# A change to a kernel

A Trainium2 kernel in raw Bass. Each change is traced through the code before it is run; then its result is given, and at the end why.

## The inputs

From the reference program:

~~~python
D_MODEL = 1024
BATCH = 1
SEQ = 256
DEPTH = 1
CHUNK = 64
D_MIX = D_MODEL
GM_GROUPS = 8
GM_GROUP_DIM = 64
GM_WIDTH = GM_GROUPS * GM_GROUP_DIM
GM_BLOCK = 128
DN_HEADS = 4
DN_HEAD_DIM = 128
DN_WIDTH = DN_HEADS * DN_HEAD_DIM
DN_CONV = 4
D_IN = 2 * GM_WIDTH + 4 * DN_WIDTH + 2 * DN_HEADS
D_FF = 2816
EPS = 1e-6
MEM_LEN = 256
FFN_RES_WEIGHT = 0.5
CONV_A_WIDTH = D_MODEL
CONV_A_K = 3
SSM_D_INNER = 2 * D_MODEL
SSM_HEAD_DIM = 64
SSM_HEADS = SSM_D_INNER // SSM_HEAD_DIM
SSM_GROUPS = 4
SSM_STATE = 128
SSM_CONV_K = 4
SSM_CHUNK = 128
SSM_CONV_CH = SSM_D_INNER + 2 * SSM_GROUPS * SSM_STATE
XATTN_HEADS = 4
XATTN_HEAD_DIM = D_MODEL // XATTN_HEADS
XATTN_SCALE = 1.0 / math.sqrt(XATTN_HEAD_DIM)
IN_SIZES = (CONV_A_WIDTH, CONV_A_WIDTH, CONV_A_WIDTH,
            SSM_D_INNER, SSM_CONV_CH, SSM_HEADS,
            D_MODEL, D_MODEL)
D_IN_PROJ = sum(IN_SIZES)
IN_SPLITS = tuple(int(v) for v in np.cumsum(IN_SIZES)[:-1])
_drawn_inputs = setup_inputs
def setup_inputs(seed=0):
    out = dict(first_inputs(seed))
    for name, value in second_inputs(seed + 1).items():
        if name != "x":
            out[name + "_2"] = value
    return out
def setup_inputs(seed=0):
    import zlib
    import numpy as np
    out = dict(_drawn_inputs(seed))
    spreads = {}
    factors = {'gm_ln_g': 2.677,
     'gm_ln_b': 6.944,
     'ffn1_norm_2': 5.396,
     'mix_norm_2': 2.768,
     'ssm_conv_b_2': 4.702,
     'ssm_d_2': 64.0,
     'ssm_norm_2': 19.15,
     'xattn_norm_2': 8.0,
     'mem_norm_2': 8.0,
     'ffn2_norm_2': 21.521,
     'final_norm_2': 7.933}
    for name, (base, spread) in spreads.items():
        noise = np.random.default_rng([zlib.crc32(name.encode()), seed]).standard_normal(out[name].shape)
        drawn = base * np.exp(spread * noise) if base else spread * noise
        out[name] = __import__('jax').numpy.asarray(drawn.astype(out[name].dtype))
    for name, factor in factors.items():
        out[name] = (out[name] * factor).astype(out[name].dtype)
    return out
~~~

## The kernel

This version passes the check below. Parts that the changes do not touch are left out, as marked.

~~~python
from contextlib import ExitStack
import numpy as np
import concourse.bass as bass
from concourse import mybir
F32 = mybir.dt.float32
F32R = mybir.dt.float32r
BF16 = mybir.dt.bfloat16
ALU = mybir.AluOpType
ACT = mybir.ActivationFunctionType
P = 128
T = 256
NT = T // P
D = 1024
KD = D // P
DFF = 2816
KFF = DFF // P
CH = 256
NCH = DFF // CH
RING = 4
# ... lines 20 to 30 left out
FIRST_HI, FIRST_LO, FIRST_XLO = 7, (3, 3), 6
SOLVE_LEVELS = [2 ** i for i in range(7)]
KTS = [(0, 1, 2, 3), (4, 5, 6, 7), (8, 9, 10, 11), (12, 13, 14, 15), (16, 17, 18, 19), (20, 21)]
DOWN = [(KTS[1], 1, "P4"), (KTS[2], 0, None), (KTS[0], 0, "P6"), (KTS[3], 0, None),
        (KTS[1], 0, "P3"), (KTS[4], 0, None), (KTS[1], 0, "P7"), (KTS[5], 0, None),
        (KTS[0], 0, "P1"), (KTS[0], 1, "P2"), (KTS[2], 1, None), ((12, 13), 1, None),
        (KTS[0], 1, "P5"), ((14, 15), 1, None), (KTS[4], 1, None), (KTS[5], 1, None)]
ADDED_TO_SLOT = [n for n, (_, _, product) in enumerate(DOWN) if product in ("P3", "P7", "P1", "P5")]
# ... lines 39 to 42 left out
def plan_stream():
    units, count = {}, [0]
    full = [(0, 1, 2, 3), (4, 5, 6, 7)]
    def add(name, granules=full):
        units[name] = Unit(name, granules, count[0])
        count[0] += len(granules)
    def add_ffn(f):
        add(f"ffn{f}.up0")
        for c in range(1, NCH):
            add(f"ffn{f}.up{c}", [tuple(range(KD))] * 2)
        for j in range(len(DOWN) // 2):
            add(f"ffn{f}.down{j}", [kts for kts, _, _ in DOWN[2 * j:2 * j + 2]])
# ... lines 55 to 69 left out
    add("m2.mix_b", second)
    for name in ("k0", "k1", "q0", "q1"):
        add("xa." + name, [tuple(range(KD))] * 2)
    for name in ("v0", "v1"):
        add("xa." + name)
    add("xa.o_a", first)
    add("xa.o_b", second)
    add_ffn(3)
    return units
B_FFN0, B_MIX1, B_FFN1, B_FFN2, B_MIX2, B_XA, B_FFN3, B_OUT = range(8)
FFN_NORM = (B_FFN0, B_FFN1, B_FFN2, B_FFN3)
class Signals:
    def __init__(self, nc, ctx):
        self.nc, self.ctx, self.made = nc, ctx, {}
    def __getitem__(self, name):
        if name not in self.made:
            self.made[name] = self.ctx.enter_context(self.nc.semaphore(name))
# ... lines 87 to 92 stand in the diff
    def sb(name, shape, dt=F32):
        size = int(np.prod(shape[1:])) * {BF16: 2, mybir.dt.uint8: 1}.get(dt, 4)
        at = place[0]
        place[0] += size + 31 & ~31
        return nc.alloc_sbuf_tensor_at(name, shape, dt, offset=at)
    ident = sb("ident", [P, P])
    up_to = sb("up_to", [P, P])
    ones = sb("ones", [P, P])
    gain = sb("gain", [P, 7, KD])
    dn_gain = sb("dn_gain", [P, 1])
    ss = sb("ss", [P, NT, 2])
    ssg = sb("ssg", [P, NT, 2])
    ms = sb("ms", [P, NT])
    msg = sb("msg", [P, NT])
    rstd = sb("rstd", [P, NT])
    half_rstd = sb("half_rstd", [P, NT])
    minus_half_rstd = sb("minus_half_rstd", [P, NT])
# ... lines 110 to 136 left out
    raw = sb("raw", [P, RING, SLOT])
    whi = sb("whi", [P, RING, SLOT], F32R)
    wlo = sb("wlo", [P, RING, SLOT], F32R)
# ... lines 140 to 146 left out
    hid_hi = cell("hid_hi", 0, [P, KFF, T], F32R)
    hid_lo = cell("hid_lo", 6, [P, KFF, T], F32R)
    gate_act = cell("gate_act", 12, [P, NT, CH])
    norm_row = cell("norm_row", 13, [P, T])
    norm_diag = cell("norm_diag", 13, [P, NT, P], plus=1024)
    low_parts = [cell(f"low_parts{j}", 12 + j, [P, 2, T], plus=2048) for j in range(2)]
    x_gained = cell("x_gained", 14, [P, NT, D])
    x_gains = cell("x_gains", 14, [P, KD + KD * T])
    first_gain, x_first = x_gains[:, 0:KD], x_gains[:, KD:KD + KD * T].rearrange("p (k t) -> p k t", k=KD)
    forms = cell("forms", 14, [P, KD, T])
    form_hi = cell("form_hi", 19, [P, KD, T], F32R)
    form_lo = [cell(f"form_lo{j}", n, [P, 4, T], F32R) for j, n in enumerate((16, 22))]
    gfinal_row = cell("gfinal_row", 23, [P, D])
    gfinal2_row = cell("gfinal2_row", 23, [P, D])
    assert scratch + 24 * CELL <= 229344, scratch
    acc = nc.alloc_psum_tensor("acc", [P, 4, 512], F32)
    work = nc.alloc_psum_tensor("work", [P, 4, 512], F32)
    def sem(name):
        return ctx.enter_context(nc.semaphore(name))
    x_loaded = sem("x_loaded")
# ... lines 167 to 173 stand in the diff
    xhi_done, xlo_done = sem("xhi_done"), sem("xlo_done")
    sq_done, squares = sem("sq_done"), sem("squares")
    pool_chain = sem("pool_chain")
    rstd_ready = sem("rstd_ready")
    half_const = sem("half_const")
    silu_done, h_done = sem("silu_done"), sem("h_done")
    ffn_low, joined, rowed, first_done = sem("ffn_low"), sem("joined"), sem("rowed"), sem("first_done")
    hidhi_done, hidlo_done = sem("hidhi_done"), sem("hidlo_done")
    forms_made, forms_rounded = sem("forms_made"), sem("forms_rounded")
    products_added = sem("products_added")
    added_to_slot = {0: sem("added_to_slot0"), 2: sem("added_to_slot2")}
    final_rows_loaded = sem("final_rows_loaded")
    final_gained, gained_squared, x_rescaled = sem("final_gained"), sem("gained_squared"), sem("x_rescaled")
    out_stored = sem("out_stored")
    S = Signals(nc, ctx)
# ... lines 189 to 196 stand in the diff
        kts = u.granules[i]
        return buf[:, (u.g + i) % RING, 0:len(kts) * u.n].rearrange("p (k n) -> p k n", n=u.n)
    def pair(q):
        return [acc[:, 2 * q + t, :] for t in range(NT)]
    def load(sp, u, i, tile, it=None):
        g = u.g + i
        if g >= RING:
            wait_lo(sp, g - RING, it)
        kt0, n = u.granules[i][0] * u.n, len(u.granules[i]) * u.n
        sp.dma_start(raw[:, g % RING, 0:n], tile[:, kt0:kt0 + n]).then_inc(raw_ready[g % RING], 16)
    KT = 512
    def first_piece(buf, granule, kts):
        return buf[:, granule, kts[0] * KT:(kts[-1] + 1) * KT]
    def load_first(sp, granule, kts, tile, signal, at=None):
        at = 4 * granule * KT if at is None else at
        sp.dma_start(first_piece(raw, granule, kts), tile[:, at + kts[0] * KT:at + (kts[-1] + 1) * KT]).then_inc(signal, 16)
    def split_hi_first(act, granule, kts, loaded, count, signal):
        act.wait_ge(loaded, count)
        act.activation(first_piece(whi, granule, kts), first_piece(raw, granule, kts), ACT.Copy).then_inc(signal, 1)
    def split_lo_first(eng, granule, kts, ready, signal):
        eng.wait_ge(*ready)
        eng.tensor_tensor(first_piece(wlo, granule, kts), first_piece(raw, granule, kts),
                          first_piece(whi, granule, kts).bitcast(F32), ALU.subtract).then_inc(signal, 1)
    def round_first(act, kt):
        act.activation(xT_hi[:, kt, :], x_first[:, kt, :], ACT.Copy, scale=first_gain[:, kt:kt + 1]).then_inc(xhi_done, 1)
    def rest_first(dve, kt):
        dve.wait_ge(xhi_done, kt + 1)
        dve.scalar_tensor_tensor(out=xT_lo[:, kt, :], in0=x_first[:, kt, :], scalar=first_gain[:, kt:kt + 1],
                                 in1=xT_hi[:, kt, :].bitcast(F32), op0=ALU.mult,
                                 op1=ALU.subtract).then_inc(xlo_done, 1)
    def split_hi(act, u, i, it=None):
        g = u.g + i
        so_far = sum(1 for n in added if n <= g and n % RING == g % RING)
        if g in added:
            act.wait_ge(added_to_slot[g % RING], 16 * so_far)
        else:
            wait(act, raw_ready[g % RING], 16 * (g // RING + 1 - so_far), it, 16)
        if g >= RING:
            wait(act, gran_done, g - RING + 1, it, RING)
        act.activation(granule(whi, u, i), granule(raw, u, i), ACT.Copy).then_inc(hi_ready, 1)
    def split_lo(eng, u, i, it=None):
# ... lines 238 to 244 stand in the diff
        kts = u.granules[i]
        for j, kt in enumerate(kts):
            kt -= k0
            for t in range(NT):
                first, last = start and j == 0, stop and j == len(kts) - 1
                mm = triple(pe, banks[t][:, 0:u.n], xhi, xlo, kt, t, hi[:, j, :], lo[:, j, :], first, last)
            if after_k is not None and j in after_k:
                after_k[j]()
        mm.then_inc(gran_done, 1)
    def triple(pe, to, xhi, xlo, kt, t, hi, lo, first, last):
        tok = slice(t * P, (t + 1) * P)
        pe.matmul(to, xhi[:, kt, tok], hi, start=first, stop=False)
        pe.matmul(to, xhi[:, kt, tok], lo, start=False, stop=False)
        return pe.matmul(to, xlo[:, kt, tok], hi, start=False, stop=last)
    PIECES = 2 * NCH
    WIDE_COLS = [(slice(0, P), slice(CH, CH + P)), (slice(P, CH), slice(CH + P, 2 * CH))]
    NARROW_COLS = (slice(0, P), slice(P, 2 * P))
    def both_parts(kt):
        return xT[:, kt, :, :].rearrange("p a t -> p (a t)")
    def row_block(pe, banks, cols, kt, hi, lo, first, last):
        for to, c in zip(banks, cols):
            if not last:
                pe.matmul(to, hi[:, c], both_parts(kt), start=first, stop=False)
            mm = pe.matmul(to[:, 0:T], lo[:, c], xT_hi[:, kt, :], start=False, stop=False)
            if last:
                mm = pe.matmul(to, hi[:, c], both_parts(kt), start=False, stop=True)
        return mm
    def multiply_first(pe, u):
        def ready(kt):
            pe.wait_ge(hi_ready, kt + 1)
            pe.wait_ge(xlo_done, kt + 1)
        for kt in range(6):
            i, j = divmod(kt, 4)
            hi, lo = granule(whi, u, i), granule(wlo, u, i)
            ready(kt)
# ... lines 280 to 286 stand in the diff
            if j == 3:
                mm.then_inc(gran_done, 1)
        hi, lo = granule(whi, u, 1), granule(wlo, u, 1)
# ... lines 290 to 296 stand in the diff
        mm.then_inc(gran_done, 1)
    def multiply_by_token(pe, u, xhi, xlo, banks, last_bank):
        wait_lo(pe, u.g)
        first, second = slice(0, 256), slice(256, 512)
        pieces = ((0, slice(0, 512), banks[0], False), (1, first, banks[1][:, first], False), (1, second, last_bank, True))
        for t, c, to, own in pieces:
            if own:
                pe.wait_ge(resid_done, 2 * B_OUT - 1)
            for i in range(2):
                if t == 0 and i == 1:
                    wait_lo(pe, u.g + 1)
                hi, lo = granule(whi, u, i), granule(wlo, u, i)
                for j, kt in enumerate(u.granules[i]):
                    mm = triple(pe, to, xhi, xlo, kt, t, hi[:, j, c], lo[:, j, c], own and i == 0 and j == 0,
                                i == 1 and j == len(u.granules[1]) - 1)
            mm.then_inc(gran_done, 1)
    def transpose_x(pe, b, half):
        if b == B_MIX1 and half == 0:
            pe.wait_ge(ident_loaded, 16)
        if b == B_FFN2:
# ... lines 317 to 319 left out
        source = x_gained if b == B_FFN2 else x
# ... lines 321 to 351 left out
    def rest_xt(dve, b, half):
        for k in range(4):
# ... lines 354 to 356 left out
            st = dve.scalar_tensor_tensor(out=xT_lo[:, kt, :], in0=xt_tile(half, k),
                                          scalar=gain[:, b, kt:kt + 1],
                                          in1=xT_hi[:, kt, :].bitcast(F32), op0=ALU.mult, op1=ALU.subtract)
# ... lines 360 to 362 left out
    def residual_half(dve, b, half, granules, banks, alpha):
        dve.wait_ge(gran_done, granules)
        if b == B_MIX2:
            dve.wait_ge(x_rescaled, NT)
# ... lines 367 to 372 left out
    def apply_final1(dve, half):
        c = slice(half * 512, (half + 1) * 512)
        dve.wait_ge(final_rows_loaded, 16)
        dve.wait_ge(resid_done, 2 * (B_FFN2 - 1) + half + 1)
# ... lines 377 to 385 left out
    def rescale_x(act):
        for t in range(NT):
            act.activation(x[:, t, :], x_gained[:, t, :], ACT.Copy, scale=rstd_final[:, t:t + 1]).then_inc(x_rescaled, 1)
    chained = [0]
    def link(pool, op):
        op.then_inc(pool_chain, 1)
        chained[0] += 1
        pool.wait_ge(pool_chain, chained[0])
    def reciprocal_rms(pool, b):
        pool.wait_ge(sq_done, 2 * b + 2)
        link(pool, pool.tensor_tensor(ms[:, :], ss[:, :, 0], ss[:, :, 1], ALU.add))
        link(pool, pool.tensor_scalar(ms[:, :], ms[:, :], 1.0 / D, EPS, ALU.mult, ALU.add))
        if b != B_FFN2:
            pool.tensor_tensor(rstd[:, :], ms[:, :], minus_half[:, 0:NT], ALU.pow).then_inc(rstd_ready, 1)
            return
        link(pool, pool.tensor_tensor(rstd_final[:, :], ms[:, :], minus_half[:, 0:NT], ALU.pow))
        pool.wait_ge(gained_squared, 2)
        link(pool, pool.tensor_tensor(msg[:, :], ssg[:, :, 0], ssg[:, :, 1], ALU.add))
        link(pool, pool.tensor_tensor(msg[:, :], msg[:, :], rstd_final[:, :], ALU.mult))
        link(pool, pool.tensor_tensor(msg[:, :], msg[:, :], rstd_final[:, :], ALU.mult))
        link(pool, pool.tensor_scalar(msg[:, :], msg[:, :], 1.0 / D, EPS, ALU.mult, ALU.add))
        link(pool, pool.tensor_tensor(rstd_both[:, :], msg[:, :], minus_half[:, 0:NT], ALU.pow))
        pool.tensor_tensor(rstd[:, :], rstd_both[:, :], rstd_final[:, :], ALU.mult).then_inc(rstd_ready, 1)
    TURNS = 3
    def ffn_loads(sp, f):
        up_tiles, down_tiles = w[f"t_ffn{f}_up"], w[f"t_ffn{f}_down"]
        def up(c, it=None):
            tile = up_tiles[c] if it is None else up_tiles[bass.ds(it * 2 + c, 1)].rearrange("a p n -> (a p) n")
            for i in range(2):
                load(sp, units[f"ffn{f}.up{c}"], i, tile[:, i * SLOT:(i + 1) * SLOT] if c else tile, it)
# ... lines 416 to 441 left out
        for n, (kts, half, product) in enumerate(DOWN):
            if n not in ADDED_TO_SLOT:
                load(sp, units[f"ffn{f}.down{n // 2}"], n % 2, down_tiles[half])
# ... lines 445 to 447 left out
    MINUS_HALF_RSTD = [minus_half_rstd[:, t:t + 1] for t in range(NT)]
    def form_operands(product):
        i, j, summed = {"P4": (0, 1, False), "P6": (1, 1, True), "P3": (0, 1, True), "P7": (1, 1, False),
                        "P1": (0, 0, True), "P2": (0, 0, False), "P5": (1, 0, True)}[product]
        tok, kts = slice(i * P, (i + 1) * P), slice(4 * j, 4 * j + 4)
        if summed:
            return form_hi[:, kts, tok], form_lo[j][:, :, tok]
        return hid_hi[:, kts, tok], hid_lo[:, kts, tok]
    FRONT_BANKS, BACK_OF_X = pair(0), pair(0)
    PRODUCT_BANK = {"P4": acc[:, 2, :], "P6": acc[:, 3, :], "P3": acc[:, 0, :], "P7": work[:, 2, :],
                    "P1": work[:, 3, :], "P2": work[:, 2, :], "P5": acc[:, 1, :]}
    def down_done(f, n):
        return units[f"ffn{f}.down0"].g + n + 1
    def multiply_form(pe, u, i, product):
        wait_lo(pe, u.g + i)
        hi, lo = granule(whi, u, i), granule(wlo, u, i)
        ahi, alo = form_operands(product)
        bank, shared = PRODUCT_BANK[product], product in ("P3", "P5")
        for j in range(4):
            pe.matmul(bank, ahi[:, j, :], hi[:, j, :], start=j == 0 and not shared, stop=False)
            pe.matmul(bank, ahi[:, j, :], lo[:, j, :], start=False, stop=False)
# ... lines 469 to 474 left out
    def ffn_tensor(pe, f):
        b = FFN_NORM[f]
        def up(c, it=None, first_half=None, after_k={}):
            u = units[f"ffn{f}.up{c}"]
            for i in range(2):
                m = 2 * c + i
                wait(pe, joined, PIECES * f + m - 1, it, 4)
                hi, lo = granule(whi, u, i), granule(wlo, u, i)
# ... lines 483 to 486 left out
                for kt in range(KD):
                    if first_half is not None and i == 0 and kt == 4:
                        wait_lo(pe, u.g + i)
                    mm = row_block(pe, ffn_pair(m), NARROW_COLS, kt, hi[:, kt, :], lo[:, kt, :], kt == 0, kt == KD - 1)
# ... lines 491 to 493 left out
        def up_first():
            u = units[f"ffn{f}.up0"]
            for i in range(2):
                pe.wait_ge(xlo_done, FIRST_XLO + 2 * b + i + 1)
                wait_lo(pe, u.g + i)
                hi, lo = granule(whi, u, i), granule(wlo, u, i)
                for m in range(2):
                    for j, kt in enumerate(u.granules[i]):
                        mm = row_block(pe, ffn_pair(m), WIDE_COLS[m], kt, hi[:, j, :], lo[:, j, :], kt == 0, kt == KD - 1)
# ... lines 503 to 525 left out
        for n, (kts, half, product) in enumerate(DOWN):
            u, i = units[f"ffn{f}.down{n // 2}"], n % 2
            if n in (0, 1):
                pe.wait_ge(joined, PIECES * f + 21 + n)
            if n in hidden_needed:
                pe.wait_ge(hidlo_done, PIECES * f + hidden_needed[n])
            if product == "P6":
                pe.wait_ge(forms_made, 3 * (f + 1))
# ... lines 534 to 539 left out
            elif f == 3 and n >= 14:
                if n == 14:
                    multiply_by_token(pe, u, hid_hi, hid_lo, BACK_OF_X, ffn_banks(NCH)[0][:, 0:256])
            else:
                multiply(pe, u, i, hid_hi, hid_lo, pair(0), n in (1, 10), n in (7, 15))
# ... lines 545 to 549 left out
    def ffn_scalar(act, f, next_units):
        b = FFN_NORM[f]
        def low(m, it=None):
            n, q = PIECES * f + m, (m + 1) % 2
            if m == 0:
                act.wait_ge(first_done, f + 1)
            else:
                wait(act, gran_done, units[f"ffn{f}.up{m // 2}"].g + m % 2 + 1, it, RING)
            if n >= 2:
                wait(act, joined, n - 1, it, 4)
            act.activation(low_parts[m % 2][:, :, :], acc[:, 2 * q:2 * q + 2, T:2 * T], ACT.Copy).then_inc(ffn_low, 1)
        def silu(m, it=None):
            n = PIECES * f + m
            wait(act, rowed, n + 1, it, 4)
            if n >= 2:
                wait(act, h_done, n - 1, it, 4)
            act.activation(gate_act[:, m % 2, :], work[:, m % 4, 0:T], ACT.Silu).then_inc(silu_done, 1)
        def round_hidden(m, it=None):
            wait(act, h_done, PIECES * f + m + 1, it, 4)
            act.activation(piece_at(hid_hi, m, it), work[:, m % 4, 0:T], ACT.Copy).then_inc(hidhi_done, 1)
        def split_up(c, i, it=None):
            split_hi(act, units[f"ffn{f}.up{c}"], i, it)
        def step(c, it=None):
            low(2 * c - 1, it)
            split_up(c + 1, 0, it)
            silu(2 * c - 1, it)
            split_up(c + 1, 1, it)
            round_hidden(2 * c - 1, it)
            low(2 * c, it)
            silu(2 * c, it)
            round_hidden(2 * c, it)
        if b:
            round_xt(act, b, 1)
        if b == B_FFN2:
# ... lines 584 to 605 left out
        if b == B_FFN2:
            rescale_x(act)
        split_up(2, 1)
        if b:
            low(2)
        silu(0)
        silu(1)
        round_hidden(0)
        silu(2)
        round_hidden(1)
        low(3)
        split_up(3, 0)
        round_hidden(2)
        silu(3)
        split_up(3, 1)
        round_hidden(3)
        low(4)
        silu(4)
        round_hidden(4)
# ... lines 625 to 634 stand in the diff
        split_hi(act, down[0], 1)
        round_hidden(19)
        low(20)
        silu(20)
        round_hidden(20)
        low(21)
        split_hi(act, down[1], 0)
        silu(21)
        split_hi(act, down[1], 1)
        round_hidden(21)
        for j in (2, 3, 4, 5):
            split_hi(act, down[j], 0)
            split_hi(act, down[j], 1)
        split_hi(act, down[6], 0)
        square_x(act, b + 1, 0)
        if b + 1 == B_FFN2:
            square_gained(act, 0)
        split_hi(act, down[6], 1)
        split_hi(act, down[7], 0)
# ... lines 654 to 657 left out
        split_hi(act, down[7], 1)
# ... lines 659 to 663 left out
    def ffn_vector(dve, f, next_units):
        b = FFN_NORM[f]
        def join(m, it=None):
            q = (m + 1) % 2
            wait(dve, ffn_low, PIECES * f + m + 1, it, 4)
            dve.tensor_tensor(work[:, m % 4, :].rearrange("p (a t) -> p a t", a=2), acc[:, 2 * q:2 * q + 2, 0:T],
                              low_parts[m % 2][:, :, :], ALU.add).then_inc(joined, 1)
        def row(m, it=None):
            wait(dve, joined, PIECES * f + m + 1, it, 4)
            dve.tensor_tensor(work[:, m % 4, 0:T], work[:, m % 4, 0:T], norm_row[:, :], ALU.mult).then_inc(rowed, 1)
        def product(m, it=None):
            wait(dve, silu_done, PIECES * f + m + 1, it, 4)
            dve.tensor_tensor(work[:, m % 4, 0:T], work[:, m % 4, T:2 * T], gate_act[:, m % 2, :],
                              ALU.mult).then_inc(h_done, 1)
        def rest_hidden(m, it=None):
            wait(dve, hidhi_done, PIECES * f + m + 1, it, 4)
            dve.tensor_tensor(piece_at(hid_lo, m, it), work[:, m % 4, 0:T], piece_at(hid_hi, m, it).bitcast(F32),
                              ALU.subtract).then_inc(hidlo_done, 1)
        def split_up(c, it=None):
            split_lo(dve, units[f"ffn{f}.up{c}"], 0, it)
        def second_piece(m, it=None):
# ... lines 685 to 688 left out
        def step(c, it=None, next_split=None):
            join(2 * c - 1, it)
            row(2 * c - 1, it)
            if next_split is None:
                split_up(c + 1, it)
            else:
                next_split()
            product(2 * c - 1, it)
            rest_hidden(2 * c - 1, it)
            if c < NCH:
                second_piece(2 * c, it)
        if b:
            rest_xt(dve, b, 1)
            split_up(1)
            join(0)
            join(1)
            split_up(2)
            join(2)
# ... lines 707 to 713 stand in the diff
            split_up(2)
        dve.wait_ge(S["mem_row_done"], ROW_OF[f] + 1)
        dlink(dve.tensor_copy(norm_row[:, :], work[:, 3, 0:T]))
        dwait(dve)
        row(0)
        row(1)
        product(0)
        row(2)
        product(1)
        rest_hidden(0)
        rest_hidden(1)
        product(2)
        join(3)
        split_up(3)
        row(3)
        rest_hidden(2)
        product(3)
        rest_hidden(3)
        second_piece(4)
# ... lines 733 to 739 stand in the diff
            c = slice(half * 512, (half + 1) * 512)
            if (t, half) in last_added:
                dve.wait_ge(*last_added[t, half])
            op = dve.scalar_tensor_tensor(out=x[:, t, c], in0=bank, scalar=alpha[t], in1=x[:, t, c],
                                          op0=ALU.mult, op1=ALU.add)
            if signal is None:
                last_added[t, half] = S["dve_chain"], dlink(op)
# ... lines 747 to 786 stand in the diff
            dve.wait_ge(*last_added[t, 1])
        if b + 1 != B_OUT:
            residual(dve, b + 1, 1, down[7], BACK_OF_X, HALF_RSTD)
        if b + 1 == B_FFN2:
            apply_final1(dve, 1)
    def ffn_pool(pool, f, next_units):
        b = FFN_NORM[f]
        def step(c, it=None):
            split_lo(pool, units[f"ffn{f}.up{c + 1}"], 1, it)
        if f:
            step(0)
        else:
            wait_lo(pool, units["ffn0.up1"].g + 1)
            reciprocal_rms(pool, 0)
        step(1)
        step(2)
        with pool.Fori(0, TURNS) as it:
            step(3, it)
            step(4, it)
        down, tiles = [units[f"ffn{f}.down{j}"] for j in range(len(DOWN) // 2)], w[f"t_ffn{f}_down"]
        def add_to_slot(n):
            kts, half, _ = DOWN[n]
            g = down[0].g + n
# ... lines 810 to 845 stand in the diff
            reciprocal_rms(pool, FFN_NORM[f] + 1)
    S8 = NT * H1
    proj = cell("proj", 0, [P, 2, NT, 512])
    k_feat = cell("k_feat", 2, [P, H1, T])
    ya_hi = cell("ya_hi", 2, [P, 4, T], F32R)
    k_tok = cell("k_tok", 3, [P, NT, 512])
    state1 = cell("state1", 3, [P, 512])
    minus_wT = cell("minus_wT", 3, [P, 512], plus=2048)
    ya_lo = cell("ya_lo", 4, [P, 4, T], F32R)
    q_feat = cell("q_feat", 5, [P, H1, T])
    v_feat = cell("v_feat", 6, [P, H1, T])
    v_beta = cell("v_beta", 7, [P, NT, 512])
    low = cell("low", 8, [P, S8, P])
    o1 = cell("o1", 8, [P, NT, 512])
    attnT = cell("attnT", 9, [P, S8, P])
    lowT = cell("lowT", 10, [P, S8, P])
    inv = cell("inv", 11, [P, S8, P])
# ... lines 863 to 907 left out
    def step(name):
        engine, n = STEP[name]
        steps_made[engine] += 1
        assert steps_made[engine] == n, f"{name} is out of order"
        return S[engine + "_steps"]
    dve_count = [0]
    def dlink(op):
        op.then_inc(S["dve_chain"], 1)
        dve_count[0] += 1
        return dve_count[0]
    def dwait(dve, n=None):
        dve.wait_ge(S["dve_chain"], dve_count[0] if n is None else n)
# ... lines 920 to 985 left out
        for kt in range(KD):
# ... lines 987 to 989 left out
    def narrow_copy(act, n, count):
        act.wait_ge(S["narrow_product"], count)
        act.activation(narrow_sum[0:2 * n, :], work[0:2 * n, 3, :], ACT.Copy).then_inc(S["narrow_copied"], 1)
    def narrow_tokens(pe, n, count, pick, dst):
        pe.wait_ge(S["narrow_copied"], count)
# ... lines 995 to 1048 left out
    def level_updates(dve, level, part):
        mask = level_mask[:, level, :].rearrange("p (a b) -> p a b", a=1).broadcast_to([P, H1, P])
        for t in range(NT):
# ... lines 1052 to 1059 left out
            elif part == 1 and level < LEVELS - 1:
                dve.wait_ge(S["inv_product"], NT * (level - 1) + t + 1)
                dve.tensor_tensor(inv[:, n, :], inv[:, n, :], product, ALU.subtract).then_inc(S["inv_ready"], 1)
# ... lines 1063 to 1068 left out
            elif part == 2:
                dve.wait_ge(S["invT_product"], NT + t + 1)
                dve.tensor_tensor(invT[0:HP, n, HP:P], invT[0:HP, n, HP:P], product[0:HP, :, 0:HP],
                                  ALU.subtract).then_inc(S["invT_ready"], 1)
# ... lines 1073 to 1078 left out
    def m1_tensor(pe):
# ... lines 1080 to 1138 left out
        def gm_mix():
# ... lines 1140 to 1142 left out
            for t in range(NT):
                for g in range(GM_G):
                    c = slice(g * GM_C, (g + 1) * GM_C)
                    for to in COLUMN_HALVES:
                        mm = pe.matmul(work[to, t, c], gm_wT[:, g, to], gm_v[:, t, c], start=True, stop=True)
# ... lines 1148 to 1204 left out
        for spot, count in zip(spots, LEVEL_STEPS_AT):
            some = [next(steps) for _ in range(count)]
# ... lines 1207 to 1238 left out
    def m1_scalar(act):
        b = B_MIX1
        wt = lambda base: (lambda blk, tap: m1_conv[:, base + blk, tap:tap + 1])
        def evac(name, j, dst, func=ACT.Copy, signal=None):
            wait_unit_done(act, units["m1." + name])
            for t in range(NT):
                act.activation(dst[:, t, :], m1_banks(j)[t], func, scale=rstd[:, t:t + 1]).then_inc(signal, 1)
            act.wait_ge(signal, evac.counts.setdefault(id(signal), 0) + NT)
            evac.counts[id(signal)] += NT
# ... lines 1248 to 1262 left out
        evac("k", 0, proj[:, 0, :, :], signal=S["proj_ready"])
# ... lines 1264 to 1288 left out
        evac("q", 1, proj[:, 1, :, :], signal=S["proj_ready"])
# ... lines 1290 to 1303 left out
        evac("v", 2, proj[:, 0, :, :], signal=S["proj_ready"])
# ... lines 1305 to 1363 left out
    def m1_vector(dve):
# ... lines 1365 to 1371 left out
        dve.tensor_tensor(ba_lo, ba_raw, ba_hi.bitcast(F32), ALU.subtract).then_inc(step("ba_split"), 1)
# ... lines 1373 to 1389 left out
        dlink(dve.scalar_tensor_tensor(out=soft, in0=soft, scalar=0.0, in1=abs_a, op0=ALU.max, op1=ALU.add))
        dve.wait_ge(*once("a_ready"))
        dwait(dve)
        dlink(dve.scalar_tensor_tensor(out=log_g, in0=soft, scalar=-1.0, in1=neg_a, op0=ALU.mult, op1=ALU.mult))
# ... lines 1394 to 1400 left out
        dlink(dve.tensor_tensor(end_decay, work[:, 3, 40:48], g_col, ALU.subtract))
# ... lines 1402 to 1411 left out
        for t in range(NT):
            n = slice(H1 * t, H1 * t + H1)
            dlink(dve.tensor_tensor(low[:, n, :], over_d(g_col[:, n]),
                                    work[:, t, :].rearrange(heads, h=H1), ALU.subtract))
# ... lines 1416 to 1445 left out
        for t in range(NT):
            n = slice(H1 * t, H1 * t + H1)
            dve.tensor_tensor(inv[:, n, :], eye, inv[:, n, :], ALU.subtract).then_inc(S["inv_ready"], 1)
# ... lines 1449 to 1457 left out
        for t in range(NT):
            n = slice(H1 * t, H1 * t + H1)
            dve.tensor_tensor(invT[:, n, :], eye, invT[:, n, :], ALU.subtract).then_inc(S["invT_ready"], 1)
# ... lines 1461 to 1516 left out
        for j in range(2):
            dve.wait_ge(S["ya_rounded"], j + 1)
            dve.tensor_tensor(flat(ya_lo[:, 2 * j:2 * j + 2, :]), bank(j),
                              flat(ya_hi[:, 2 * j:2 * j + 2, :]).bitcast(F32), ALU.subtract).then_inc(S["ya_split"], 1)
# ... lines 1521 to 1533 left out
        for j in range(2):
            dve.wait_ge(S["yb_rounded"], j + 1)
            dve.scalar_tensor_tensor(out=flat(yb_lo[:, 2 * j:2 * j + 2, :]), in0=bank(j), scalar=dn_gain[:, :],
                                     in1=flat(yb_hi[:, 2 * j:2 * j + 2, :]).bitcast(F32), op0=ALU.mult,
                                     op1=ALU.subtract).then_inc(S["yb_split"], 1)
# ... lines 1539 to 1661 left out
    def await_read(eng, name):
        if name in READ_BY_VECTOR:
            eng.wait_ge(S["dve_read"], NT * (READ_BY_VECTOR.index(name) + 1))
        else:
            eng.wait_ge(S["act_read"], NT * (READ_BY_SCALAR.index(name) + 1))
# ... lines 1667 to 1698 left out
    def m2_tensor(pe):
# ... lines 1700 to 1708 left out
        def features(name, slot, before, signal):
            def go():
# ... lines 1711 to 1713 left out
                to_features(pe, proj[:, slot, :, :], 0).then_inc(S[signal], 1)
# ... lines 1715 to 1747 left out
        def y_head(g, t):
            for h in range(HPG):
                c = slice(h * SSM_HD, (h + 1) * SSM_HD)
                for to in COLUMN_HALVES:
                    mm = pe.matmul(work[to, 2, c], mix[t][:, h, to], x_tok[g][:, t, c], start=True, stop=True)
# ... lines 1753 to 1848 left out
    def m2_scalar(act):
# ... lines 1850 to 1870 left out
        def act_conv(wait_value, dst, first, signal):
            act.wait_ge(S["ssm_conv"], wait_value)
            for blk in range(4):
                act.activation(dst[:, blk, :], conv_out[:, blk, :] , ACT.Silu,
                               bias=m_ssm_bias[:, first + blk:first + blk + 1]).then_inc(S[signal], 1)
# ... lines 1876 to 2076 left out
    def m2_vector(dve):
# ... lines 2078 to 2093 left out
        dve.tensor_tensor(dt_lo, dt_raw[:, :, :], dt_hi.bitcast(F32), ALU.subtract).then_inc(step("dt_split"), 1)
# ... lines 2095 to 2105 left out
        dlink(dve.scalar_tensor_tensor(out=dt_, in0=dt_in, scalar=0.0, in1=dt_abs, op0=ALU.max, op1=ALU.add))
# ... lines 2107 to 2117 left out
        dlink(dve.tensor_tensor(w_end, ctot, csum, ALU.subtract))
# ... lines 2119 to 2265 left out
    def rest_a(dve, half):
        dve.wait_ge(S["ya_rounded2"], half + 1)
        k = slice(4 * half, 4 * half + 4)
        dve.tensor_tensor(flat(yaT_lo[:, k, :]), flat(conv_out), flat(yaT_hi[:, k, :]).bitcast(F32),
                          ALU.subtract).then_inc(S["ya_parts"], 1)
    def y2_rest(dve, g):
        for blk in range(4):
            if blk % 2 == 0:
                dve.wait_ge(S["y2_rounded"], 4 * g + blk + 2)
            dve.scalar_tensor_tensor(out=y2_lo[g][:, blk, :], in0=feature_block(0, blk),
                                     scalar=ssm_gain[:, 4 * g + blk:4 * g + blk + 1],
                                     in1=y2_hi[g][:, blk, :].bitcast(F32), op0=ALU.mult,
                                     op1=ALU.subtract).then_inc(S["y2_split"], 1)
    def m_rest(dve, half):
        for j in range(2):
            dve.wait_ge(S["m_rounded"], 2 * half + j + 1)
            k = slice(4 * half + 2 * j, 4 * half + 2 * j + 2)
            dve.tensor_tensor(flat(mT_lo[:, k, :]), bank(j), flat(mT_hi[:, k, :]).bitcast(F32),
                              ALU.subtract).then_inc(S["m_split"], 1)
    def mem_rest(dve, half):
        for k in range(4):
            if k % 2 == 0:
                dve.wait_ge(S["mem_rounded"], 4 * half + k + 2)
            dve.scalar_tensor_tensor(out=memT_lo[:, 4 * half + k, :], in0=mem_raw[:, 4 * half + k, :],
                                     scalar=mem_gain[:, 4 * half + k:4 * half + k + 1],
                                     in1=memT_hi[:, 4 * half + k, :].bitcast(F32), op0=ALU.mult,
                                     op1=ALU.subtract).then_inc(S["mem_split"], 1)
# ... lines 2293 to 2356 left out
    def xa_tensor(pe):
# ... lines 2358 to 2364 left out
        def run_features(unit, xh, at):
            for i in range(2):
# ... lines 2367 to 2372 left out
                hi, lo, banks = granule(whi, u, i), granule(wlo, u, i), m2_banks(name)
                for kt in range(KD):
# ... lines 2375 to 2378 left out
                    for blk in range(2):
# ... lines 2380 to 2383 left out
                        mm = pe.matmul(banks[blk][:, 0:T], lo[:, kt, c], xh[:, kt, 0, :], start=False, stop=False)
# ... lines 2385 to 2450 left out
    def xa_scalar(act):
# ... lines 2452 to 2458 left out
        def low_part(unit, i):
            wait(act, gran_done, units["xa." + unit].g + i + 1)
# ... lines 2461 to 2466 left out
        def features(signal, n, dst, at, ready):
            act.wait_ge(S[signal], n)
# ... lines 2469 to 2532 left out
    def xa_vector(dve):
# ... lines 2534 to 2554 left out
        def rest(hp):
            for j in range(2):
                dve.wait_ge(S["attn_rounded"], 2 * hp + j + 1)
                k = slice(4 * hp + 2 * j, 4 * hp + 2 * j + 2)
                dve.tensor_tensor(attnT_lo[:, k, :], bank(2 + j).rearrange("p (k t) -> p k t", k=2),
                                  attnT_hi[:, k, :].bitcast(F32), ALU.subtract).then_inc(S["attn_split"], 1)
# ... lines 2561 to 2621 left out
              (fold[:, :], w["c_fold"])]
    def start_scalar(act):
        load_x_first(act, "x_first0", (0, 2))
        load_x_first(act, "third_pieces", (2, 4))
        act.wait_ge(half_const, 2)
        alink(act.activation(junk[:, 0:NT * H1], minus_half[:, :], ACT.Copy))
        await_own(act)
        weights = ((S["first_w0"], 16), (S["first_w1"], 16), (S["third_pieces"], 32), (raw_ready[0], 16),
                   (S["fifth_pieces"], 32), (S["fifth_pieces"], 32), (raw_ready[1], 16), (raw_ready[1], 16))
        x_pieces = {0: (S["x_first0"], 16), 6: (S["x_first6"], 16)}
        for kt in range(KD):
            split_hi_first(act, kt // 4, (kt % 4,), *weights[kt], hi_ready)
            if kt in x_pieces:
                act.wait_ge(*x_pieces[kt])
            round_first(act, kt)
        split_hi_first(act, 2, (0, 1), S["third_w"], 16, hi_ready)
        split_hi_first(act, 2, (2, 3), raw_ready[2], 16, hi_ready)
# ... lines 2639 to 2645 stand in the diff
        pool.wait_ge(half_const, 2)
    def load_x_first(eng, signal, kts):
        c = slice(KD + kts[0] * T if kts[0] else 0, KD + kts[1] * T)
        eng.dma_start(x_gains[:, c], w["t_x"][:, c]).then_inc(S[signal], 16)
    def start_tensor(pe):
        pe.wait_ge(half_const, 2)
        for _ in range(RUN_IN):
            pe.matmul(work[:, 3, 0:P], ones[:, :], ones[:, :], start=True, stop=True)
    def load_x(eng, half):
        c = slice(half * 512, (half + 1) * 512)
        eng.dma_start(x[:, :, c], w["x"][0, :, c].rearrange("(t p) d -> p t d", p=P)).then_inc(x_loaded, 16)
    out_tile = cell("out_tile", 14, [P, NT, D])
    FRONT, BACK = slice(0, 512), slice(512, D)
    BACK_BANKS = BACK_OF_X
    LAST_QUARTER = slice(768, D)
    FRONT_GAINED, MEAN_SQUARED, BACK_SCALED = 1, (2, 4), (3, 5)
    OUT_ADDS = ((0, BACK, BACK_BANKS[0]), (1, BACK, BACK_BANKS[1]), (1, LAST_QUARTER, ffn_banks(NCH)[0][:, 0:256]))
# ... lines 2663 to 2866 left out
~~~

## The check

Each version is built for the chip and then run in the instruction-level simulator with its race detector on. The run must end, and the outputs must be finite and agree with the reference within bounds. A version can fail by a data race, a semaphore race, a deadlock, NaN or inf, wrong values, a read of memory that it has not written, or a refusal by the build. The simulator fills memory that was never written with NaN and refuses most reads of bytes that still belong to an earlier tile.

## Change 1, to the kernel above

~~~diff
--- before.py
+++ after.py
@@ -87,6 +87,7 @@
         return self.made[name]
 def build(nc, w, out, row_scratch):
     units = plan_stream()
+    of_down = {units[f"ffn{f}.down0"].g + n for f in range(4) for n in range(len(DOWN))}
     added = {units[f"ffn{f}.down0"].g + n for f in range(4) for n in ADDED_TO_SLOT}
     ctx = ExitStack()
     place = [nc.sbuf_base + 31 & ~31]
@@ -167,7 +168,7 @@
     ident_loaded, params_loaded = sem("ident_loaded"), sem("params_loaded")
     raw_ready = [sem(f"raw_ready{s}") for s in range(RING)]
     hi_ready = sem("hi_ready")
-    lo_even, lo_odd = sem("lo_even"), sem("lo_odd")
+    lo_by_vector, lo_by_gpsimd = sem("lo_by_vector"), sem("lo_by_gpsimd")
     gran_done = sem("gran_done")
     resid_done = sem("resid_done")
     xt_done = sem("xt_done")
@@ -189,8 +190,14 @@
     block = ctx.enter_context(nc.Block())
     def wait(eng, s, value, it=None, per=0):
         eng.wait_ge(s, value if it is None else it * per + value)
+    def lo_signal(g):
+        by_vector = [n for n in range(g + 1) if n % 2 == 0 or n in of_down]
+        if g in by_vector:
+            return lo_by_vector, len(by_vector) + FIRST_LO[0]
+        return lo_by_gpsimd, g + 1 - len(by_vector) + FIRST_LO[1]
     def wait_lo(eng, g, it=None):
-        wait(eng, lo_odd if g % 2 else lo_even, g // 2 + 1 + FIRST_LO[g % 2], it, RING // 2)
+        signal, count = lo_signal(g)
+        wait(eng, signal, count, it, RING // 2)
     def wait_unit_done(eng, u, it=None):
         wait(eng, gran_done, u.g + len(u.granules), it, RING)
     def granule(buf, u, i):
@@ -238,7 +245,7 @@
         g = u.g + i
         wait(eng, hi_ready, g + 1 + FIRST_HI, it, RING)
         eng.tensor_tensor(granule(wlo, u, i), granule(raw, u, i), granule(whi, u, i).bitcast(F32),
-                          ALU.subtract).then_inc(lo_odd if g % 2 else lo_even, 1)
+                          ALU.subtract).then_inc(lo_signal(g)[0], 1)
     def multiply(pe, u, i, xhi, xlo, banks, start, stop, it=None, after_k=None, k0=0):
         wait_lo(pe, u.g + i, it)
         hi, lo = granule(whi, u, i), granule(wlo, u, i)
@@ -280,7 +287,7 @@
             for m in range(2):
                 for to, c in zip(ffn_pair(m), WIDE_COLS[m]):
                     pe.matmul(to, hi[:, j, c], both_parts(kt), start=kt == 0, stop=False)
-            pe.wait_ge(lo_odd if i else lo_even, j + 1)
+            pe.wait_ge(lo_by_gpsimd if i else lo_by_vector, j + 1)
             for m in range(2):
                 for to, c in zip(ffn_pair(m), WIDE_COLS[m]):
                     mm = pe.matmul(to[:, 0:T], lo[:, j, c], xT_hi[:, kt, :], start=False, stop=False)
@@ -290,7 +297,7 @@
         for m in range(2):
             for kt in (6, 7):
                 ready(kt)
-                pe.wait_ge(lo_odd, kt - 3)
+                pe.wait_ge(lo_by_gpsimd, kt - 3)
                 mm = row_block(pe, ffn_pair(m), WIDE_COLS[m], kt, hi[:, kt - 4, :], lo[:, kt - 4, :], False, kt == KD - 1)
             if m == 0:
                 mm.then_inc(first_done, 1)
@@ -625,10 +632,10 @@
         with act.Fori(0, TURNS) as it:
             step(3, it)
             step(4, it)
+        act.wait_ge(forms_made, 3 * f + 1)
+        act.activation(form_hi[:, :, :], forms[:, :, :], ACT.Copy).then_inc(forms_rounded, 1)
         step(9)
         down = [units[f"ffn{f}.down{j}"] for j in range(len(DOWN) // 2)]
-        act.wait_ge(forms_made, 3 * f + 1)
-        act.activation(form_hi[:, :, :], forms[:, :, :], ACT.Copy).then_inc(forms_rounded, 1)
         low(19)
         split_hi(act, down[0], 0)
         silu(19)
@@ -707,7 +714,7 @@
         else:
             split_lo_first(dve, 2, (0, 1), (hi_ready, KD + 1), S["third_lo"])
             join(0)
-            split_lo_first(dve, 2, (2, 3), (hi_ready, KD + 2), lo_even)
+            split_lo_first(dve, 2, (2, 3), (hi_ready, KD + 2), lo_by_vector)
             join(1)
             split_lo(dve, units["ffn0.up1"], 1)
             join(2)
@@ -733,7 +740,27 @@
         with dve.Fori(0, TURNS) as it:
             step(3, it)
             step(4, it)
+        def block_of(i, j):
+            return forms[:, 4 * j:4 * j + 4, i * P:(i + 1) * P]
+        def form(to, other, op):
+            dlink(dve.tensor_tensor(block_of(*to), block_of(*to), block_of(*other), op))
+            dwait(dve)
+        dve.wait_ge(hidlo_done, PIECES * f + 8)
+        if b == B_FFN2:
+            dve.wait_ge(x_rescaled, NT)
+        dlink(dve.tensor_tensor(forms[:, :, :], hid_hi[:, 0:KD, :].bitcast(F32), hid_lo[:, 0:KD, :].bitcast(F32), ALU.add))
+        dwait(dve)
+        form((1, 1), (1, 0), ALU.subtract)
+        form((1, 0), (0, 0), ALU.add)
+        form((0, 0), (1, 1), ALU.subtract)
+        form((0, 1), (0, 0), ALU.subtract)
+        dve.sem_inc(forms_made, 1)
         step(9)
+        dve.wait_ge(forms_rounded, f + 1)
+        for j in range(2):
+            kts = slice(4 * j, 4 * j + 4)
+            dve.tensor_tensor(form_lo[j][:, :, :], forms[:, kts, :], form_hi[:, kts, :].bitcast(F32),
+                              ALU.subtract).then_inc(forms_made, 1)
         down = [units[f"ffn{f}.down{j}"] for j in range(len(DOWN) // 2)]
         last_added = {}
         def add_to_x(t, half, bank, alpha, signal=None, value=None):
@@ -747,40 +774,50 @@
             else:
                 op.then_inc(signal, 1)
                 last_added[t, half] = signal, value
-        step(10, None, lambda: split_lo(dve, down[0], 0))
-        step(11, None, lambda: split_lo(dve, down[1], 0))
-        split_lo(dve, down[2], 0)
+        def lo(n):
+            split_lo(dve, down[n // 2], n % 2)
+        step(10, None, lambda: lo(0))
+        lo(1)
+        step(11, None, lambda: lo(2))
+        lo(3)
         if b + 1 == B_MIX2:
             dve.wait_ge(x_rescaled, NT)
         dve.wait_ge(sq_done, 2 * (b + 1))
         dve.wait_ge(gran_done, down_done(f, 0))
         add_to_x(0, 0, PRODUCT_BANK["P4"], MINUS_HALF_RSTD)
         add_to_x(0, 1, PRODUCT_BANK["P4"], HALF_RSTD)
-        split_lo(dve, down[3], 0)
+        lo(4)
+        lo(5)
+        lo(6)
         dve.wait_ge(gran_done, down_done(f, 2))
         add_to_x(0, 0, PRODUCT_BANK["P6"], HALF_RSTD)
         add_to_x(1, 0, PRODUCT_BANK["P6"], MINUS_HALF_RSTD)
-        split_lo(dve, down[4], 0)
+        lo(7)
+        lo(8)
+        lo(9)
         dve.wait_ge(gran_done, down_done(f, 6))
         add_to_x(1, 0, PRODUCT_BANK["P7"], HALF_RSTD)
         add_to_x(1, 1, PRODUCT_BANK["P7"], MINUS_HALF_RSTD, products_added, 2 * f + 1)
-        split_lo(dve, down[5], 0)
+        lo(10)
         dve.wait_ge(gran_done, down_done(f, 8))
         add_to_x(0, 0, FRONT_BANKS[0], HALF_RSTD)
         add_to_x(1, 0, FRONT_BANKS[1], HALF_RSTD, products_added, 2 * f + 2)
         add_to_x(0, 0, PRODUCT_BANK["P1"], HALF_RSTD, resid_done, 2 * b + 1)
+        lo(11)
+        add_to_x(1, 1, PRODUCT_BANK["P1"], MINUS_HALF_RSTD)
         if b + 1 == B_FFN2:
             apply_final1(dve, 0)
-        split_lo(dve, down[6], 0)
-        add_to_x(1, 1, PRODUCT_BANK["P1"], MINUS_HALF_RSTD)
+        lo(12)
         dve.wait_ge(gran_done, down_done(f, 9))
         add_to_x(0, 1, PRODUCT_BANK["P2"], HALF_RSTD)
         add_to_x(1, 1, PRODUCT_BANK["P2"], MINUS_HALF_RSTD)
-        split_lo(dve, down[7], 0)
+        lo(13)
+        lo(14)
         if b == B_FFN0:
             dve.wait_ge(params_loaded, 16 * len(PARAMS))
         if b + 1 != B_OUT:
             rest_xt(dve, b + 1, 0)
+        lo(15)
         for u in next_units:
             split_lo(dve, u, 0)
         for t in range(NT):
@@ -810,36 +847,9 @@
             wait_lo(pool, g - RING)
             pool.dma_start(raw[:, g % RING, :], tiles[half][:, kts[0] * KT:(kts[-1] + 1) * KT],
                            accum_op=ALU.add).then_inc(added_to_slot[g % RING], 16)
-        def block_of(i, j):
-            return forms[:, 4 * j:4 * j + 4, i * P:(i + 1) * P]
-        def form(to, other, op):
-            link(pool, pool.tensor_tensor(block_of(*to), block_of(*to), block_of(*other), op))
-        pool.wait_ge(hidlo_done, PIECES * f + 8)
-        if b == B_FFN2:
-            pool.wait_ge(x_rescaled, NT)
-        link(pool, pool.tensor_tensor(forms[:, :, :], hid_hi[:, 0:KD, :].bitcast(F32), hid_lo[:, 0:KD, :].bitcast(F32),
-                                      ALU.add))
-        form((1, 1), (1, 0), ALU.subtract)
-        form((1, 0), (0, 0), ALU.add)
-        form((0, 0), (1, 1), ALU.subtract)
-        form((0, 1), (0, 0), ALU.subtract)
-        pool.sem_inc(forms_made, 1)
         step(9)
-        for j in range(2):
-            pool.wait_ge(forms_rounded, f + 1)
-            kts = slice(4 * j, 4 * j + 4)
-            pool.tensor_tensor(form_lo[j][:, :, :], forms[:, kts, :], form_hi[:, kts, :].bitcast(F32),
-                               ALU.subtract).then_inc(forms_made, 1)
-        split_lo(pool, down[0], 1)
-        add_to_slot(4)
-        split_lo(pool, down[1], 1)
-        add_to_slot(6)
-        add_to_slot(8)
-        split_lo(pool, down[2], 1)
-        split_lo(pool, down[3], 1)
-        add_to_slot(12)
-        for j in (4, 5, 6, 7):
-            split_lo(pool, down[j], 1)
+        for n in ADDED_TO_SLOT:
+            add_to_slot(n)
         for u in next_units:
             split_lo(pool, u, 1)
         if f < 3:
@@ -2639,7 +2649,7 @@
     def start_vector(dve):
         for kt in range(KD):
             rest_first(dve, kt)
-            split_lo_first(dve, kt // 4, (kt % 4,), (hi_ready, kt + 1), lo_odd if kt // 4 else lo_even)
+            split_lo_first(dve, kt // 4, (kt % 4,), (hi_ready, kt + 1), lo_by_gpsimd if kt // 4 else lo_by_vector)
     def start_pool(pool):
         pool.memset(ones[:, :], 1.0).then_inc(half_const, 1)
         pool.memset(minus_half[:, :], -0.5).then_inc(half_const, 1)
~~~

### Trace

1. The diff in order.
- `of_down` holds the granule numbers of all 16 down granules of each FFN.
- `lo_even`/`lo_odd` become `lo_by_vector`/`lo_by_gpsimd`. `lo_signal(g)` picks signal and count; `wait_lo`, `split_lo`, `multiply_first`, the FFN0 start and `start_vector` use the new names.
- Scalar: `wait_ge(forms_made, 3 * f + 1)` and the `form_hi` activation move ahead of `step(9)`.
- Vector takes the `forms` arithmetic (cells 14-15), the `form_lo` parts (cells 16 and 22) and the odd down splits. `apply_final1(dve, 0)` and the P1 add to (1,1) swap.
- GpSimd loses forms and down splits; it keeps `step(9)`, four `add_to_slot`, and the next units.

2. Do the counts agree at the start? Granule 0: `by_vector` = [0], count 1+3 = 4; `start_vector` gives four increments. Granule 1: gpsimd count 2-1+3 = 4; also four. Granule 2: vector 5, one increment from the (2,3) half, since the (0,1) half signals `third_lo`. Granule 3: gpsimd 5, incremented by `split_lo(dve, units["ffn0.up1"], 1)`. That signal has two writers, but the waiting line `wait_lo(pool, units["ffn0.up1"].g + 1)` stands before GpSimd's first split, so its own increments start only after Vector's fifth.

3. In the loops, `wait` adds `it * RING // 2` = 2. A turn holds up4 and up5: two even granules by Vector and two odd by GpSimd, 2 each; no loop granule is in `of_down`. On turn 2 the base plus 4 covers up8 and up9. After the loop up10 is numbered statically: `plan_stream` numbers every up unit, so the counts continue.

4. Down granules: all 16 are by vector, and the code issues `lo(0)` to `lo(15)` each once, in ascending order: 0, 1, 2, 3, then 4-6, 7-9, 10, 11, 12, 13, 14, 15. So the k-th increment belongs to the k-th granule. Sixteen is even, so parity is unchanged and `split_lo(dve, u, 0)`/`split_lo(pool, u, 1)` on the next units meet their signals. Counts close.

5. Is the Vector forms arithmetic ordered? `dve.wait_ge(hidlo_done, PIECES * f + 8)` covers pieces 0-7; each `rest_hidden` waited on `hidhi_done`, so Scalar's `hid_hi` writes are covered too. Every form step is `dlink` plus `dwait`. The VectorE page of the Trainium skill warns that a same-engine read after write is not safe without a semaphore; `dwait(dve)` after each op supplies it. `dve.sem_inc(forms_made, 1)` follows the last `dwait`, so it cannot run ahead of the data. Operands are SBUF fp32 from partition 0, so legal.

6. Cells 14-15: for FFN0 they held `x_gains`. Scalar's reads end with `xhi_done`, which `rest_first` awaited; Vector's own reads ended with `xlo_done`, which PE needed before pieces that Vector has since joined. The 32-byte tail of `x_gains` in cell 16 is covered likewise before `form_lo[0]`. For FFN2 they held `x_gained`, and `wait_ge(x_rescaled, NT)` is kept. Users of the cells in the left-out mixers are not visible.

7. Does the moved Scalar wait make a cycle? Scalar waits on `forms_made` right after its loop. Vector's forms come after its own loop, whose last trip (c = 8) needs `low`, `silu`, `round_hidden` of pieces 15 and 16, all in Scalar's loop. Vector needs `low(17)` first in `step(9)`, after `sem_inc`. No cycle. Later `forms_rounded` >= f+1 was signalled before Scalar's `step(9)`, and two more increments reach 3(f+1), which PE awaits for P6.

8. `step(10, None, lambda: lo(0))`: join 19, row 19, `lo(0)`. Scalar does `low(19)`, the high split of 0, `silu(19)`, the high split of 1, `round_hidden(19)`. Granule 0 needs `gran_done` of up9's first half; granule 1 of its second half, which `low(19)` already awaited. Then product 19, rest 19, piece 20, `lo(1)`. In `step(11)`, `lo(2)` needs the high split after `low(21)`; product 21 needs `silu(21)` after that split. `rest_hidden(21)` follows the high split of 3, and `lo(3)` follows it. Closed.

9. Middle trips, with Scalar splitting 4-11 in order. `lo(4)`: GpSimd's add waits for `lo(0)`, and slot 0 needs PE product 0. `lo(5)`: the load waits for `lo(1)`, and PE 1 needs join 21, done. `lo(6)`: GpSimd waits for `lo(2)`, and PE 2 (P6) needs forms and `lo(2)`. `lo(7)` needs PE 3. `lo(8)` needs the add after `lo(4)`, and PE 4. `lo(9)` needs the load after `lo(5)`, and PE 5. None of these needs a Vector add placed later among the printed lines. The add of P7 sets `products_added`, after PE 6, which needs `lo(6)`. `lo(10)` needs PE 6, already awaited. PE 8 needs `lo(8)`, done.

10. Late trips. Granule 12 needs the add after `lo(8)` and PE 8. Its high split precedes `square_x` on Scalar. For FFN1, `square_gained(act, 0)` needs `apply_final1(dve, 0)`, which now stands before `lo(12)` and waits on `resid_done` of the P1 add just above. `lo(13)` and `lo(14)` follow the P2 adds; granule 13 needs PE 9, granule 14 needs PE 10. Their low splits precede `rest_xt`.

11. Is `lo(15)` behind `rest_xt(dve, b + 1, 0)` a cycle? It would be if PE transposed half 0 only after granule 15. Scalar's lines 654-657 stand between the high splits of 14 and 15, and the matching rounding and the PE transpose lines are left out. Granule 15's high split itself needs only PE 11 and a load after `lo(11)`. If the rounding stands in those four lines, the passing code already needed the transposes before PE 15, and nothing then waits on `lo(15)`; the Vector lines in the same place (`params_loaded`, then `rest_xt`) mirror such a layout. This stays a residual risk. For f = 3 `rest_xt` is skipped, and `multiply_by_token` finds 14 and 15 directly split.

12. Accumulating DMAs: the DMA page warns of other access beside an accumulate. Slots of 4, 6, 8, 12 are 0, 2, 0, 0. `wait_lo(pool, g - RING)` means the earlier granule's low split has read `raw`, after its high split. The add of 8 awaits `lo(4)`, whose high split awaited the full count of add 4. So each accumulate is alone, and the counts 16, 32, 48 on slot 0 keep their order.

13. The swapped P1 add to (1,1): `last_added[1, 1]` holds `products_added` at 2f+1, and `add_to_x` waits for it. The later P2 add waits on `dve_chain`. Closed. Reuse of `wlo`: the high split of g waits on `gran_done` of g-4, and the low split follows it through `hi_ready`.

14. Forecast: no fault follows from the printed lines. The riskiest new access is Vector's in-place `forms` chain read by Scalar, closed by `dwait(dve)` before `dve.sem_inc(forms_made, 1)`. The placement of `lo(15)` behind `rest_xt` is the remaining chance of a hang. A pass is expected.

Verdict before the run: it passes the check (chance of passing: 81 in 100).

### Result

The version passed the check. It also gave the right result on a Trainium2 chip.

## Why change 1 passed

A near version failed with a semaphore race:

~~~text
SemaphoreRace: DVE (I-3137) increments semaphore 109:lo_odd from 14 to 15 and is not ordered after SP (I-272)'s wait for it >= 14, which can be met by Pool (I-5069) (incremented it to 14) and also by this update: on hardware the wait may pass after either.
~~~

From that version to this one (the hunks that bear on the fault; 4 others are left out):

~~~diff
--- before.py
+++ after.py
@@ -88,4 +88,5 @@
 def build(nc, w, out, row_scratch):
     units = plan_stream()
+    of_down = {units[f"ffn{f}.down0"].g + n for f in range(4) for n in range(len(DOWN))}
     added = {units[f"ffn{f}.down0"].g + n for f in range(4) for n in ADDED_TO_SLOT}
     ctx = ExitStack()
@@ -168,5 +169,5 @@
     raw_ready = [sem(f"raw_ready{s}") for s in range(RING)]
     hi_ready = sem("hi_ready")
-    lo_even, lo_odd = sem("lo_even"), sem("lo_odd")
+    lo_by_vector, lo_by_gpsimd = sem("lo_by_vector"), sem("lo_by_gpsimd")
     gran_done = sem("gran_done")
     resid_done = sem("resid_done")
@@ -190,6 +191,12 @@
     def wait(eng, s, value, it=None, per=0):
         eng.wait_ge(s, value if it is None else it * per + value)
+    def lo_signal(g):
+        by_vector = [n for n in range(g + 1) if n % 2 == 0 or n in of_down]
+        if g in by_vector:
+            return lo_by_vector, len(by_vector) + FIRST_LO[0]
+        return lo_by_gpsimd, g + 1 - len(by_vector) + FIRST_LO[1]
     def wait_lo(eng, g, it=None):
-        wait(eng, lo_odd if g % 2 else lo_even, g // 2 + 1 + FIRST_LO[g % 2], it, RING // 2)
+        signal, count = lo_signal(g)
+        wait(eng, signal, count, it, RING // 2)
     def wait_unit_done(eng, u, it=None):
         wait(eng, gran_done, u.g + len(u.granules), it, RING)
@@ -239,5 +246,5 @@
         wait(eng, hi_ready, g + 1 + FIRST_HI, it, RING)
         eng.tensor_tensor(granule(wlo, u, i), granule(raw, u, i), granule(whi, u, i).bitcast(F32),
-                          ALU.subtract).then_inc(lo_odd if g % 2 else lo_even, 1)
+                          ALU.subtract).then_inc(lo_signal(g)[0], 1)
     def multiply(pe, u, i, xhi, xlo, banks, start, stop, it=None, after_k=None, k0=0):
         wait_lo(pe, u.g + i, it)
~~~

Change 1 gives Vector every down low split, while GpSimd still splits the last odd up granule. For FFN0, up10 is granules 20 and 21 and down0 is 22 and 23. GpSimd's `step(9)` splits 21. Vector's `lo(1)` splits 23 and waits only for `hi_ready`. The high split of 23 waits for PE granule 19, so nothing printed puts 23 after GpSimd's 21.

The near version signalled both on `lo_odd`, chosen by `g % 2`. By its formula granule 21 makes 10+1+3 = 14 and granule 23 makes 15. These are the message's Pool and DVE updates. SP's wait for 14 is likely `wait_lo(sp, g - RING)` before the load of granule 25 (down entry 3) into the slot of 21.

The rule behind the message: an increment that a wait does not count, but that could stand in for one that it counts, must be ordered after that wait or after the increments that it counts. `if g in by_vector:` keeps it here. Even granules and all of `of_down` count on `lo_by_vector`, the remaining odd ones on `lo_by_gpsimd`, and `split_lo` increments what `wait_lo` awaits. At the start Vector makes the first five `lo_by_gpsimd` increments, and `wait_lo(pool, units["ffn0.up1"].g + 1)` holds GpSimd until then.

The trace in hindsight. The forecast was right. Steps 2 to 4 decided it: counts recomputed, sixteen down splits in order, and the handover between writers at the start closed. They never said that 21 and 23 are unordered, which the separate names make harmless; step 14 put the main risk in the `forms` chain.

Step 12 is false for FFN0: "Slots of 4, 6, 8, 12 are 0, 2, 0, 0". Down starts at granule 22, so they are 2, 0, 2, 2, and "16, 32, 48 on slot 0" belongs to slot 2. Step 9's "slot 0 needs PE product 0" has the same slip: for FFN0 that slot is 2. The ordering arguments of both steps survive.

Step 11 guessed at left-out lines, and step 6 left the mixers' cells open; the run settles both for the checked program.

To carry over. When part of a series of signals moves to another engine, list who makes each increment of each semaphore. Where two engines share one and a wait does not count all their increments, find the wait that orders the handover, or check that the count is split by engine in both the increment and the wait.
